# Two-layer trunk: chunked delta-rule mixer, forget-gate attention and convolutional feed-forward

A Trainium2 kernel in Tile, and a series of changes to it. Each change is traced through the code, then its result is given.

The kernel runs an even layer (`rwkv` heads beside a short convolution) and an odd layer (attention with a forget gate), each followed by layer norm and a feed-forward block. The weights of the large projections come in through `load`, are split into a high and a low part by `halves`, and are multiplied on TensorE, mostly into `pg` banks. Each pair of heads is a Python generator `rwkv`, and `pump` advances the generators oldest first, at most three steps per call, so that their small matmuls fall between the large ones. A generator handles four chunks of 64 tokens: it builds `ni`, which is I + N, inverts the 16-row diagonal blocks of I - N on VectorE after a trip through DRAM, couples the blocks on TensorE, and then walks the chunks with the state held in `sv`. Dependencies between accesses to a tile order the engines, and each tag has a fixed number of slots, with four PSUM banks behind `psm`.

## The inputs

The reference program's inputs, by name, type and shape:

~~~text
x: float32 [1, 256, 2048]
ln_g: float32 [2, 2, 2048]
ln_b: float32 [2, 2, 2048]
ev_w_in: float32 [1, 2048, 6432]
ev_mu: float32 [1, 3360]
ev_w0: float32 [1, 1024]
ev_w2: float32 [1, 64, 1024]
ev_a0: float32 [1, 1024]
ev_a2: float32 [1, 64, 1024]
ev_g2: float32 [1, 160, 1024]
ev_k_k: float32 [1, 1024]
ev_k_a: float32 [1, 1024]
ev_r_k: float32 [1, 16, 64]
ev_lnx_g: float32 [1, 1024]
ev_lnx_b: float32 [1, 1024]
ev_v0: float32 [0, 1024]
ev_v1: float32 [0, 1024, 32]
ev_v2: float32 [0, 32, 1024]
ev_conv_w: float32 [1, 3, 1024]
ev_w_out: float32 [1, 2048, 2048]
od_w_in: float32 [1, 2048, 6160]
od_b_f: float32 [1, 16]
od_w_out: float32 [1, 2048, 2048]
ff_w_up: float32 [2, 2048, 11264]
ff_conv_w: float32 [2, 3, 11264]
ff_conv_b: float32 [2, 11264]
ff_w_down: float32 [2, 5632, 2048]
~~~

## The kernel

This version passes the check below. Parts that the changes do not touch are left out, as marked.

~~~python
import math
from contextlib import ExitStack
import numpy as np
import concourse.bass as bass
from concourse import mybir
F32 = mybir.dt.float32
F32R = mybir.dt.float32r
AF = mybir.ActivationFunctionType
ALU = mybir.AluOpType
PSUM = bass.MemoryType.PSUM
P = 128
T = 256
HD = 64
CH = 64
NCK = T // CH
BASE = 16
FH = 128
LN_EPS = 1e-5
GN_EPS = 64e-5
ALPHA = 4 ** 0.25
NEG = -1e30
C_DEC = math.exp(-0.5)
PIECE = 4
CHUNK = 8
NUT, NY, NZ, ND, NRAW, NNI = 1, 2, 1, 1, 4, 3
AHEAD = 3
STEPS = 3
ROWS = 4
WAIT = (2, 4, 6, 22, 4)
FOXW = (4, 2, 2, 15)
ORDER = "rrc"
def even_order(nr, nc):
    n = dict(r=0, c=0)
    o = []
    while n["r"] < nr:
        k = ORDER[len(o) % len(ORDER)]
        o.append((k, n[k]))
        n[k] += 1
    return o + [("c", q) for q in range(n["c"], nc)]
def _cols(w, sel, pad=0):
    a = w[:, sel]
    if pad:
        a = np.concatenate([a, np.zeros((w.shape[0], pad), w.dtype)], axis=1)
    return a
def _wtiles(blocks):
    out = []
    for b in blocks:
        k = b.shape[0] // P
        out.append(b.reshape(k, P, P).transpose(1, 0, 2).reshape(P, k * P))
    return np.ascontiguousarray(np.stack(out))
def _vec(v):
    return v.reshape(-1, P).T
def _constants():
    c = {}
    c["ident"] = np.eye(P, dtype=np.float32)
    blk = np.zeros((P, P), np.float32)
    blk[:64, :64] = 1.0
    blk[64:, 64:] = 1.0
    c["blk"] = blk
    s = np.arange(P)[:, None] % CH
    t = np.arange(CH)[None, :]
    strict = (s < t).astype(np.float32)
    incl = (s <= t).astype(np.float32)
    c["mq"] = np.concatenate([strict, incl, incl, strict], axis=1)
    c["eye"] = (s == t).astype(np.float32)
    c["off"] = (s // BASE > t // BASE).astype(np.float32)
    c["scan"] = np.tile((np.arange(T) % CH != 0).astype(np.float32), (P, 1))
    q = np.arange(P)[:, None]
    k = np.arange(P)[None, :]
    c["caus"] = np.where(k <= q, 0.0, NEG).astype(np.float32)
    return c
def _pack(d):
    offs, parts, o = {}, [], 0
    for n, a in d.items():
        a = np.ascontiguousarray(a)
        assert a.shape[0] == P
        offs[n] = (o, a.shape[1])
        o += a.shape[1]
        parts.append(a)
    return np.ascontiguousarray(np.concatenate(parts, axis=1)), offs
def layout(i):
    i = {n: np.asarray(a) for n, a in i.items()}
    D = i["x"].shape[2]
    KT = D // P
    RW = i["ev_w0"].shape[1]
    NR = RW // P
    CW = i["ev_conv_w"].shape[2]
    NCV = CW // P
    F = i["ff_w_down"].shape[1]
    NF = F // P
    H = i["od_b_f"].shape[1]
# ... lines 92 to 97 left out
    RC = R0 + 288
    bl = [w[:, R0:R0 + 128], w[:, R0 + 128:R0 + 256], np.tile(w[:, R0 + 256:RC], (1, 4))]
    mub = [mu[R0:R0 + 128], mu[R0 + 128:R0 + 256], np.tile(mu[R0 + 256:RC], 4)]
    for kind, p in even_order(NR, NCV):
        for q in range(3):
            if kind == "r":
                sl = slice(q * RW + p * P, q * RW + (p + 1) * P)
                mub.append(mu[sl])
            else:
                o = RC + q * CW + p * P
                sl = slice(o, o + P)
                mub.append(np.zeros(P, mu.dtype))
            bl.append(w[:, sl])
    arr["w_ev"] = _wtiles(bl)
    cut = lambda m: [m[:, j * P:(j + 1) * P] for j in range(m.shape[1] // P)]
# ... lines 113 to 115 left out
    for h in range(H):
        for q in range(3):
            bl.append(w[:, q * D + h * P:q * D + (h + 1) * P])
    arr["w_od"] = _wtiles(bl)
    arr["w_odo"] = _wtiles(cut(i["od_w_out"][0]))
    for l in range(2):
# ... lines 122 to 126 left out
        arr[f"w_dn{l}"] = _wtiles(cut(i["ff_w_down"][l]))
    arr["w2a2"] = np.ascontiguousarray(np.concatenate([i["ev_w2"][0], i["ev_a2"][0]], axis=0))
    g2 = i["ev_g2"][0]
    arr["g2a"] = np.ascontiguousarray(g2[0:P])
    arr["g2b"] = np.tile(g2[P:], (4, 1))
    for l in range(2):
        arr[f"cprm{l}"] = np.ascontiguousarray(np.concatenate(
            [_vec(i["ff_conv_w"][l, t]) for t in range(3)] + [_vec(i["ff_conv_b"][l])], axis=1))
    prm = {}
    for l in range(2):
        for s in range(2):
            prm[f"lg{l}{s}"] = _vec(i["ln_g"][l, s])
            prm[f"lb{l}{s}"] = _vec(i["ln_b"][l, s])
    prm["mu"] = np.stack(mub, axis=1)
    for n in ("w0", "a0", "k_k", "k_a", "lnx_g", "lnx_b"):
        prm[n] = _vec(i["ev_" + n][0])
    prm["r_k"] = _vec(i["ev_r_k"][0].reshape(-1))
    for t in range(3):
        prm[f"sc{t}"] = _vec(i["ev_conv_w"][0, t])
    prm["b_f"] = np.concatenate([i["od_b_f"][0], np.zeros(P - H, np.float32)])[:, None]
    arr["prm"], poff = _pack(prm)
    con = _constants()
    con["one"] = np.ones((P, 1), np.float32)
    con["lneps"] = np.full((P, 1), LN_EPS, np.float32)
    con["gneps"] = np.full((P, 1), GN_EPS, np.float32)
    keep = ("ident", "one", "lneps", "gneps")
    arr["con"], coff = _pack({n: con[n] for n in keep})
    arr["cone"], cfg["eoff"] = _pack({n: v for n, v in con.items() if n not in keep and n != "caus"})
    arr["caus"] = con["caus"]
    cfg["poff"] = poff
    cfg["coff"] = coff
    return arr, cfg
class Trunk:
    def __init__(self, tc, ctx, cfg, a, out):
# ... lines 161 to 163 left out
        self.mp = ctx.enter_context(tc.tile_pool(name="main", bufs=1))
        self.wp = ctx.enter_context(tc.tile_pool(name="wgt", bufs=1))
        self.tp = ctx.enter_context(tc.tile_pool(name="tmp", bufs=1))
        self.pg = ctx.enter_context(tc.tile_pool(name="pg", bufs=4, space=PSUM))
        self.pm = ctx.enter_context(tc.tile_pool(name="pm", bufs=4, space=PSUM))
# ... lines 169 to 171 left out
        self.lead = self.pending = False
    def nm(self, s):
        self.uid += 1
        return f"{s}_{self.uid}"
    def tmp(self, cols=T, dt=F32, tag="tmp", bufs=8):
        return self.tp.tile([P, cols], dt, tag=tag, name=self.nm(tag), bufs=bufs)
    def psm(self):
        return self.pm.tile([P, 512], F32, tag="m", name=self.nm("psm"))
    def act(self, out, in_, func, bias=0.0, scale=1.0, **kw):
        return self.nc.scalar.activation(out=out, in_=in_, func=func, bias=bias, scale=scale, **kw)
    def nle(self, out, in_, func, bias=0.0, scale=1.0, **kw):
        i = self.act(out, in_, func, bias, scale, **kw)
        self.behind(i, self.fence)
        return i
    def behind(self, i, j):
        self.tc.add_manual_dep(i.ins, j.ins.name, mybir.DependencyInfo(
            mybir.DependencyClass.NoSync, mybir.DependencyReason.DATA), reason="table")
    def set_fence(self, after):
        self.fence = self.nc.scalar.preload_act_table_set("natural_log_exp_and_others")
        self.behind(self.fence, after)
    def stt(self, out, in0, scalar, in1, op0, op1):
        return self.nc.vector.scalar_tensor_tensor(out=out, in0=in0, scalar=scalar, in1=in1, op0=op0, op1=op1)
    def tt(self, out, in0, in1, op, eng=None):
        return (eng or self.nc.vector).tensor_tensor(out=out, in0=in0, in1=in1, op=op)
    def split(self, dst, src):
        self.nc.scalar.copy(out=dst[:, 0:T], in_=src)
        self.tt(dst[:, T:2 * T], src, dst[:, 0:T].bitcast(F32), ALU.subtract)
    def load(self, src, cols, view=None):
        raw = self.wp.tile([P, CHUNK * P], F32, tag="raw", name=self.nm("raw"), bufs=NRAW)
        dst = raw[:, 0:cols]
        self.nc.sync.dma_start(out=dst if view is None else view(dst), in_=src)
        return raw
    def halves(self, raw, o, n):
        nc = self.nc
        wh = self.wp.tile([P, PIECE * P], F32R, tag="wh", name=self.nm("wh"), bufs=6)
        wl = self.wp.tile([P, PIECE * P], F32R, tag="wl", name=self.nm("wl"), bufs=6)
        src = raw[:, o * P:(o + n) * P]
        nc.scalar.copy(out=wh[:, 0:n * P], in_=src)
        self.tt(wl[:, 0:n * P], src, wh[:, 0:n * P].bitcast(F32), ALU.subtract)
        return wh, wl
    def mms(self, p, hl, n, k0, xs, K, parts=()):
        nc = self.nc
        def mm(out, lhsT, rhs, start=False, stop=False):
            return nc.tensor.matmul(out, lhsT=lhsT, rhs=rhs, start=start, stop=stop)
        for k in range(n):
            x = xs[k0 + k]
            if k0 + k in parts:
                c = slice(k * P, (k + 1) * P)
                for q, (wh, wl) in zip(p, hl):
                    mm(q[:, 0:T], wh[:, c], x[:, 0:T], start=k0 + k == 0)
                    mm(q[:, T:2 * T], wl[:, c], x[:, 0:T])
                for q, (wh, wl) in zip(p, hl):
                    mm(q[:, T:2 * T], wh[:, c], x[:, T:2 * T])
                continue
            for q, (wh, wl) in zip(p, hl):
# ... lines 227 to 232 left out
    def pump(self):
        self.now += 1
        n = 0
        for g in list(self.gens):
            if g[1] <= self.now:
                self.step(g)
                n += 1
                if n == STEPS:
                    break
    def step(self, g):
        self.lead = True
        try:
            g[1] = self.now + (next(g[0]) or 1)
        except StopIteration:
            self.gens.remove(g)
    def small(self, i):
        if self.lead:
            self.behind(i, self.lastmm)
            if self.lastsm is not None:
                self.behind(i, self.lastsm)
        self.lead = False
        self.lastsm = i
        self.pending = True
        return i
    def bank(self):
        return self.pg.tile([P, 2 * T], F32, tag="g", name=self.nm("psg"))
    def chunk(self, ps, w, j, k0, xs, one=False):
        K = len(xs)
        nk = min(CHUNK, K - k0)
        raw = self.load(w[j, :, k0 * P:(k0 + nk) * P], nk * P)
        for o in range(0, nk, PIECE):
            n = min(PIECE, nk - o)
            hl = self.halves(raw, o, n)
            if not one:
                self.mms([ps], [hl], n, k0 + o, xs, K)
# ... lines 268 to 275 left out
    def gemm(self, w, j, xs, one=False):
        ps = self.bank()
        for k0 in range(0, len(xs), CHUNK):
            self.chunk(ps, w, j, k0, xs, one)
        return ps
    def gemm2(self, w, xs):
        ps = [self.bank(), self.bank()]
        ks = list(range(0, len(xs), CHUNK))
        for j in range(2):
            for k0 in ks[:-1]:
                self.chunk(ps[j], w, j, k0, xs)
        while self.gens:
            self.pump()
        for j in range(2):
            self.chunk(ps[j], w, j, ks[-1], xs)
        return ps
# ... lines 292 to 309 left out
        def piece(k0):
            n = min(4, self.KT - k0)
            hl = []
            for j in (0, 2):
                raw = self.load(w[j:j + 2, :, k0 * P:(k0 + n) * P].rearrange("j p c -> p j c"), 2 * n * P,
                                lambda d: d.rearrange("p (j c) -> p j c", j=2))
                hl += [self.halves(raw, 0, n), self.halves(raw, n, n)]
            return n, hl
# ... lines 318 to 330 left out
    def evac_late(self, ps, out, scale):
        uv = self.tmp(2, tag="uv", bufs=4)
        self.nc.scalar.copy(out=uv, in_=ps[:, T:T + 2])
        self.tt(uv, uv, ps[:, T + 2:T + 4], ALU.add)
        t = self.tmp(tag="ev", bufs=2)
        self.stt(t, self.mean, uv[:, 0:1], ps[:, 0:T], ALU.mult, ALU.subtract)
        self.stt(t, t, -1.0, self.rstd, ALU.mult, ALU.mult)
        if scale is None:
            self.act(out, t, AF.Identity, bias=uv[:, 1:2])
        else:
            self.nc.vector.tensor_scalar(out=out, in0=t, scalar1=uv[:, 1:2], scalar2=scale, op0=ALU.add, op1=ALU.mult)
    def evac(self, ps, out, scale=None):
        if isinstance(ps, tuple):
            return self.evac_late(ps[0], out, scale)
        t = self.tmp(tag="ev", bufs=2)
        if scale is None:
            self.nc.scalar.copy(out=t, in_=ps[:, T:2 * T])
            self.tt(out, ps[:, 0:T], t, ALU.add)
        else:
            self.act(t, ps[:, T:2 * T], AF.Identity, scale=scale)
            self.stt(out, ps[:, 0:T], scale, t, ALU.mult, ALU.add)
    def proj_ln(self, w, xs, l, s, x, wn=None):
        with self.tc.tile_pool(name="z", bufs=1, reuse_waits="tile") as zp:
            return self._proj_ln(zp, w, xs, l, s, x, wn)
    def _proj_ln(self, zp, w, xs, l, s, x, wn):
        nc, KT = self.nc, self.KT
        NS = min(4, KT - 2)
        S = zp.tile([P, 2 * T], F32, tag="lnS", name=self.nm("lnS"), bufs=1)
# ... lines 359 to 362 left out
        if wn is not None:
            gb = zp.tile([P, KT, 4], F32R, tag="gb", name=self.nm("gb"), bufs=1)
# ... lines 365 to 386 left out
        for j in range(KT):
            zj = zp.tile([P, T], F32, tag="z", name=self.nm("z"), bufs=KT)
# ... lines 389 to 398 left out
            if j == NS:
                pt = self.psm()
                nc.tensor.matmul(pt[:, 0:T], lhsT=self.ones_s, rhs=S[:, 0:T], start=True, stop=True)
                shift = zp.tile([P, T], F32, tag="shift", name=self.nm("shift"), bufs=1)
# ... lines 403 to 419 left out
        def rest():
# ... lines 421 to 429 left out
            self.mean = self.mp.tile([P, T], F32, tag="mean", name=self.nm("mean"), bufs=1)
# ... lines 431 to 433 left out
            self.rstd = self.mp.tile([P, T], F32, tag="rstd", name=self.nm("rstd"), bufs=1)
# ... lines 435 to 459 left out
        def hook(k0, n):
            if k0 == 0:
                rest()
            for k in range(k0, k0 + n):
                apply(k, nc.gpsimd)
        first = self.gemm4_late(wn, xp, hook)
        return nx, first
    def xtile(self):
        return self.mp.tile([P, 2 * T + 6], F32R, tag="x", name=self.nm("x"), bufs=self.KT)
    def con(self, n):
        if n in self.cfg["coff"]:
            o, c = self.cfg["coff"][n]
            return self.cn[:, o:o + c]
        o, c = self.cfg["eoff"][n]
        return self.cne[:, o:o + c]
    def prm(self, n):
        o, c = self.cfg["poff"][n]
        return self.pr[:, o:o + c]
    def start(self):
        nc = self.nc
        self.fence = nc.scalar.preload_act_table_set("exp_and_others")
        self.ones = self.mp.tile([P, P], F32, tag="ones", name="ones")
        nc.gpsimd.memset(self.ones, 1.0 / self.cfg["D"])
        self.ones_s = self.mp.tile([P, P], F32, tag="ones_s", name="ones_s")
        nc.gpsimd.memset(self.ones_s, 1.0 / (P * min(4, self.KT - 2)))
        self.pad = []
        for q in range(4):
            t = self.tmp(T + 2, tag=f"pad{q}", bufs=1)
            nc.gpsimd.memset(t[:, 0:2], 0.0)
            self.pad.append(t)
    def constants(self):
        nc, a = self.nc, self.a
        self.pr = self.mp.tile([P, a["prm"].shape[1]], F32, tag="prm", name="prm")
        nc.sync.dma_start(out=self.pr, in_=a["prm"])
        self.cn = self.mp.tile([P, a["con"].shape[1]], F32, tag="con", name="con")
        nc.sync.dma_start(out=self.cn, in_=a["con"])
    def even(self):
        tc, cfg, a = self.tc, self.cfg, self.a
        NR, NCV = cfg["NR"], cfg["NCV"]
        with tc.tile_pool(name="evm", bufs=1, reuse_waits="tile") as mpool:
            x, M = self.even_in(mpool)
            return self.proj_ln(a["w_evo"], M, 0, 0, x, a["w_up0"])
    def even_in(self, mpool):
        tc, nc, cfg, a = self.tc, self.nc, self.cfg, self.a
        NR, NCV, KT = cfg["NR"], cfg["NCV"], self.KT
        w = a["w_ev"]
        with ExitStack() as ctx:
            ep = ctx.enter_context(tc.tile_pool(name="even", bufs=1, reuse_waits="tile"))
            dp = ctx.enter_context(tc.tile_pool(name="evd", bufs=1, space=bass.MemoryType.DRAM))
            def et(shape, tag, bufs=1, dt=F32):
                return ep.tile([P] + shape, dt, tag=tag, name=self.nm(tag), bufs=bufs)
            def mt(dt):
                return mpool.tile([P, 2 * T], dt, tag="M", name=self.nm("M"), bufs=NR + NCV)
            self.et, self.dp = et, dp
            x = []
            def loadx(k0, n):
                raw = self.load(a["xt"][:, k0 * T:(k0 + n) * T], n * T)
                for k in range(n):
                    xt = self.xtile()
                    self.split(xt, raw[:, k * T:(k + 1) * T])
                    x.append(xt)
            first = self.gemm4(w, x, loadx)
            self.constants()
            def const(n):
                t = et([a[n].shape[1]], n)
                nc.sync.dma_start(out=t, in_=a[n])
                return t
            self.cne = const("cone")
            w2a2 = self.load(a["w2a2"], NR * P)
            nmu = et([3 + 3 * (NR + NCV)], "nmu")
            nc.gpsimd.tensor_scalar(out=nmu, in0=self.prm("mu"), scalar1=-1.0, scalar2=1.0, op0=ALU.mult, op1=ALU.add)
            half = {}
            for n, m, o in (("w0", 0.5, 0.0), ("a0", 0.5, 0.0), ("k_a", 0.5, 0.0), ("k_a", -0.5, 1.0)):
                q = n if o == 0.0 else "n" + n
                half[q] = et([NR], "h" + q)
                nc.gpsimd.tensor_scalar(out=half[q], in0=self.prm(n), scalar1=m, scalar2=o, op0=ALU.mult, op1=ALU.add)
            self.half = half
            self.inv = []
            zero = et([2 * CH], "zero")
            nc.gpsimd.memset(zero, 0.0)
            for q in range(2):
                Ld = dp.tile([NCK, P, CH], F32, tag=f"Ld{q}", name=f"Ld{q}")
                Ud = dp.tile([NCK, P, 2, CH], F32, tag=f"Ud{q}", name=f"Ud{q}")
                nc.gpsimd.dma_start(out=Ud.rearrange("c p q t -> p c (q t)"), in_=zero.unsqueeze(1).broadcast_to([P, NCK, 2 * CH]))
                self.inv.append((Ld, Ud))
            npad = [0]
            def padded(ps):
                t = self.pad[npad[0] % 4]
                npad[0] += 1
                self.evac(ps, t[:, 2:T + 2])
                return t
            mu = self.prm("mu")
            def shifted(ps, j, out):
                t = padded(ps)
                q = self.tmp()
                self.act(q, t[:, 2:T + 2], AF.Identity, scale=nmu[:, j:j + 1])
                return self.stt(out, t[:, 1:T + 1], mu[:, j:j + 1], q, ALU.mult, ALU.add)
            L = et([T], "bon", AHEAD)
            shifted(first[0], 0, L)
            self.act(L[0:64], L[0:64], AF.Tanh)
            G = self.tmp(), self.tmp()
            for g, ps, q in zip(G, first[1:3], (1, 2)):
                shifted(ps, q, g)
                self.act(g, g, AF.Tanh, scale=0.5)
                nc.gpsimd.tensor_scalar(out=g, in0=g, scalar1=0.5, scalar2=0.5, op0=ALU.mult, op1=ALU.add)
            Ga = et([2, NCK, CH], "UT", NUT).rearrange("p n c t -> p (n c t)").bitcast(F32R)
            self.split(Ga, G[0])
            Gb = et([NCK, CH], "Y", NY).rearrange("p c t -> p (c t)").bitcast(F32R)
            nc.scalar.copy(out=Gb, in_=G[1])
            for r in (slice(32, 64), slice(96, 128)):
                self.tt(Gb[r], G[1][r], Gb[r].bitcast(F32), ALU.subtract)
            lora, gates = [], []
            def loras():
                yield 2
                for p in range(NR):
                    t = mt(F32)
                    for q, n in enumerate(("w0", "a0")):
                        ps = self.psm()
                        r = slice(q * 64, (q + 1) * 64)
                        self.small(nc.tensor.matmul(ps[:, 0:T], lhsT=w2a2[r, p * P:(p + 1) * P], rhs=L[r], start=True, stop=True))
                        tanh = self.act(t[:, q * T:(q + 1) * T], ps[:, 0:T], AF.Tanh, bias=half[n][:, p:p + 1], scale=0.5)
                    lora.append(t)
                    if p < NR - 1:
                        yield
                self.set_fence(tanh)
                ga = self.load(a["g2a"], NR * P)
                gb = self.load(a["g2b"], NR * P)
                for o in range(0, NR, PIECE):
                    n = min(PIECE, NR - o)
                    gh, gl = self.halves(ga, o, n)
                    bh, bl = self.halves(gb, o, n)
                    nc.gpsimd.tensor_copy(out=bh[64:P, 0:n * P], in_=bl[64:P, 0:n * P].bitcast(F32))
                    yield 2
                    for p in range(n):
                        ps = self.psm()
                        c = slice(p * P, (p + 1) * P)
                        k = [(gh[:, c], Ga[:, 0:T]), (gh[:, c], Ga[:, T:2 * T]), (gl[:, c], Ga[:, 0:T]),
                             (bh[:, c], Gb)]
                        for q, (lhsT, rhs) in enumerate(k):
                            self.small(nc.tensor.matmul(ps[:, 0:T], lhsT=lhsT, rhs=rhs, start=q == 0, stop=q == len(k) - 1))
                        gate = et([T], "gate", NR)
                        nc.scalar.copy(out=gate, in_=ps[:, 0:T])
                        gates.append(gate)
                        yield
            self.gates = gates
            self.gens.append([loras(), 0])
            self.step(self.gens[0])
            M = [None] * (NR + NCV)
            def pair(p, j):
                rkv = []
                for q in range(3):
                    ps = first[3] if j + q == 3 else self.gemm(w, j + q, x)
                    t = et([T], f"rkv{q}", 2)
                    dve = shifted(ps, j + q, t)
                    rkv.append(t)
                return rkv, dve
            def conv(p, j):
                pb, pc, ph = [self.gemm(w, j + q, x) for q in range(3)]
                gb = self.tmp()
                self.evac(pb, gb)
                gc = self.tmp()
                self.evac(pc, gc)
                hh = self.tmp()
                self.evac(ph, hh)
                u = self.pad[npad[0] % 4]
                npad[0] += 1
                dve = self.tt(u[:, 2:T + 2], gc, hh, ALU.mult)
                c = self.tmp()
                self.act(c, u[:, 2:T + 2], AF.Identity, scale=self.prm("sc2")[:, p:p + 1])
                self.stt(c, u[:, 1:T + 1], self.prm("sc1")[:, p:p + 1], c, ALU.mult, ALU.add)
                self.stt(c, u[:, 0:T], self.prm("sc0")[:, p:p + 1], c, ALU.mult, ALU.add)
                self.tt(c, c, gb, ALU.mult)
                M[NR + p] = mt(F32R)
                self.split(M[NR + p], c)
                return dve
            def done(p):
                M[p] = mt(F32R)
                return M[p]
            for n, (kind, p) in enumerate(even_order(NR, NCV)):
                j = 3 + 3 * n
                if kind == "r":
                    rkv = pair(p, j)[0]
                    while len(lora) < NR:
                        self.pump()
                    self.gens.append([self.rwkv(p, rkv, lora[p], done), 0])
                else:
                    conv(p, j)
            while self.gens:
                self.pump()
            return x, M
    def rwkv(self, p, rkv, lora, done):
# ... lines 651 to 653 left out
        HV = (slice(0, 64), slice(64, 128))
        HS = tuple((n, h, HV[1 - n]) for n, h in enumerate(HV))
        def c3(t):
            return t.rearrange("p (c t) -> p c t", c=NCK)
        def mm(out, lhsT, rhs, start=True, stop=True):
            return self.small(nc.tensor.matmul(out, lhsT=lhsT, rhs=rhs, start=start, stop=stop))
        def tr(out, x, h, at=0):
            i = self.con("ident")[h, h]
            if at:
                return mm(out, x, i)
            return self.small(nc.tensor.transpose(out=out, in_=x, identity=i))
        sq = et([T], "etmp", 4)
# ... lines 666 to 669 left out
        cs = et([T], "cs")
        nc.vector.tensor_tensor_scan(out=cs, data0=self.con("scan"), data1=sw, initial=0.0, op0=ALU.mult, op1=ALU.add)
        self.tt(sw, cs, sw, ALU.subtract, nc.gpsimd)
        einc = et([T], "einc")
# ... lines 674 to 680 left out
        self.tt(kf, k, f, ALU.mult, nc.gpsimd)
        yield WAIT[0]
        psn = self.psm()
        mm(psn[:, 0:T], self.con("blk"), sq)
        rn = et([T], "etmp", 4)
        nc.vector.tensor_scalar(out=rn, in0=psn[:, 0:T], scalar1=1e-24, scalar2=None, op0=ALU.max)
# ... lines 687 to 689 left out
        self.stt(kn, k, self.prm("k_k")[:, pc], rn, ALU.mult, ALU.mult)
        ar = et([NCK, 2, CH], "ar", AHEAD)
        bk = et([NCK, 2, CH], "bk")
        for n, h, o in HS:
            self.tt(ar[h, :, 1 - n, :], c3(r[h]), c3(einc[h]), ALU.mult)
            self.tt(bk[h, :, 1 - n, :], c3(kf[h]), c3(einv[h]), ALU.mult)
        for n, h, o in HS:
            self.stt(ar[h, :, n, :], c3(kn[h]), -1.0, c3(eexc[h]), ALU.mult, ALU.mult)
        self.stt(kn, ta, 1.0, kn, ALU.add, ALU.mult)
        for n, h, o in HS:
            self.stt(bk[h, :, n, :], c3(kn[h]), 0.5, c3(einv[h]), ALU.mult, ALU.mult)
        rk = et([T], "etmp", 4)
        self.stt(rk, r, self.prm("r_k")[:, pc], kf, ALU.mult, ALU.mult)
        pend = et([NCK], "pend", AHEAD)
        nc.scalar.copy(out=pend, in_=c3(einc)[:, :, CH - 1])
        yield WAIT[1]
        pm = [self.psm().rearrange("p (c f) -> p c f", c=NCK) for _ in HV]
        for c in range(NCK):
            for n, h, o in HS:
                mm(pm[n][:, c], bk[h, c], ar[h, c])
        eye = self.con("eye").unsqueeze(1).broadcast_to([P, NCK, CH])
        m = []
        ni = et([NCK, CH], "ni", NNI)
        for n, h, o in HS:
            t = et([NCK, 2, CH], f"m{n}", AHEAD)
            mask = self.con("mq")[:, n * 128:n * 128 + 128].unsqueeze(1).broadcast_to([P, NCK, 2 * CH])
            self.tt(t.rearrange("p c q t -> p c (q t)"), pm[n], mask, ALU.mult)
            self.tt(ni[h], t[h, :, n], eye[h], ALU.add, nc.gpsimd)
            nc.gpsimd.tensor_copy(out=t[h, :, n], in_=ar[h, :, n])
            m.append(t)
        Ld, Ud = self.inv[p % 2]
        DQ = nc.sync, nc.scalar
        NB = CH // BASE
        nb = 2 * NCK
        DQ[0].dma_start(out=Ld.rearrange("c p f -> p c f"), in_=ni)
        X = et([2, BASE, BASE], "D", ND)
        lv = Ld.rearrange("c (h b t) (e s) -> b e (c h) t s", h=2, b=NB, e=NB)
        for b in range(NB):
            DQ[0].dma_start(out=X[b * nb:(b + 1) * nb, 0], in_=lv[b, b])
        yield
        sv = et([2, NCK, CH], "sv", AHEAD)
        tok = et([2, NCK, CH], "tok", AHEAD)
        pt = [self.psm() for _ in HV]
        for c in range(NCK):
            cc = slice(c * CH, (c + 1) * CH)
            for n, h, o in HS:
                tr(pt[n][:, cc], bk[h, c].rearrange("p q t -> p (q t)"), h)
            for n, h, o in HS:
                tr(pt[n][o, T + c * CH:T + (c + 1) * CH], v[h, cc], h, o.start)
        for n, h, o in HS:
            nc.scalar.copy(out=tok[:, n].rearrange("p c t -> p (c t)"), in_=pt[n][:, 0:T])
            nc.scalar.copy(out=sv[o, n], in_=c3(pt[n][o, T:2 * T]))
        yield
        psb = self.psm()
        mm(psb[:, 0:T], self.con("blk"), rk)
        bon = et([T], "bon", AHEAD)
        self.tt(bon, psb[:, 0:T], v, ALU.mult)
        self.act(bon, bon, AF.Identity, bias=self.prm("lnx_b")[:, pc])
        yield WAIT[2]
        n = NB * nb
        A = X[0:n, 0]
        for i in range(1, BASE - 1):
            j = BASE - 1 - i
            pr = et([BASE * BASE // 4], "pr", 2)[0:n, 0:i * j].rearrange("p (a b) -> p a b", a=i)
            self.tt(pr, A[:, 0:i, i:i + 1].broadcast_to([n, i, j]), A[:, i:i + 1, i + 1:].broadcast_to([n, i, j]), ALU.mult)
            self.tt(A[:, 0:i, i + 1:], A[:, 0:i, i + 1:], pr, ALU.add)
            if i % ROWS == 0:
                yield
        nc.vector.tensor_copy(out=X[0:n, 1], in_=A.rearrange("p a b -> p b a"))
        uv = Ud.rearrange("c (h b r) q (e t) -> b e (c h) q r t", h=2, b=NB, e=NB)
        for b in range(NB):
            for q in range(2):
                DQ[q].dma_start(out=uv[b, b][:, q], in_=X[b * nb:(b + 1) * nb, q])
        UT = et([2, NCK, CH], "UT", NUT)
        DQ[0].dma_start(out=UT, in_=Ud.rearrange("c p q t -> p q c t"))
        yield WAIT[3]
        psz = self.psm()
        for c in range(NCK):
            for n, h, o in HS:
                mm(psz[h, c * CH:(c + 1) * CH], ni[h, c], UT[h, 1, c])
        Z = ni
        off = self.con("off").unsqueeze(1).broadcast_to([P, NCK, CH])
        self.tt(Z, c3(psz[:, 0:T]), off, ALU.mult)
        yield
        U = UT[:, 0]
        for q in range(NB - 1):
            psu = self.psm()
            for c in range(NCK):
                for n, h, o in HS:
                    mm(psu[h, c * CH:(c + 1) * CH], Z[h, c], U[h, c])
            U = et([NCK, CH], "Y", NY)
            self.tt(U, c3(psu[:, 0:T]), UT[:, 0], ALU.add)
            yield
        pr = self.psm()
        py = pr[:, T:2 * T]
        for c in range(NCK):
            cc = slice(c * CH, (c + 1) * CH)
            for n, h, o in HS:
                q = slice(0, P) if c else o
                mm(pr[h, cc], m[n][q, c, n], sv[q, n, c])
            if c:
                for n, h, o in HS:
                    mm(py[h, cc], ar[h, c, 1 - n], sv[h, n, c], stop=False)
            R = et([HD], "R", 3)
            nc.scalar.copy(out=R, in_=pr[:, cc])
            yield
            psa = self.psm()
            for n, h, o in HS:
                mm(psa[h, 0:64], U[h, c], R[h])
            if 0 < c < NCK - 1:
                ps = self.psm()
                for n, h, o in HS:
                    mm(ps[h, 0:64], self.con("ident")[h, h], sv[h, n, c], stop=False)
            for n, h, o in HS:
                nc.scalar.copy(out=sv[h, n, c], in_=psa[h, 0:64])
            yield
            if c == 0:
                ps = self.psm()
            if c < NCK - 1:
                for n, h, o in HS:
                    mm(ps[h, 0:64], tok[:, n, c], sv[:, n, c], start=c == 0)
            for n, h, o in HS:
                mm(py[h, cc], m[n][:, c, 1 - n], sv[:, n, c], start=c == 0)
            if c < NCK - 1:
                for n, h, o in HS:
                    nc.scalar.mul(out=sv[h, n, c + 1], in_=ps[h, 0:64], mul=pend[h, c:c + 1])
                yield
        def bc(t):
            return t.unsqueeze(2).broadcast_to([P, NCK, CH])
        AX = mybir.AxisListType.X
        y = et([NCK, CH], "y", 2)
        nc.scalar.copy(out=y, in_=c3(py))
        st = et([2, NCK], "gst", 2)
        nc.vector.tensor_reduce(out=st[:, 0], in_=y, axis=AX, op=ALU.add)
        nc.vector.tensor_scalar(out=st[:, 0], in0=st[:, 0], scalar1=1.0 / HD, scalar2=None, op0=ALU.mult)
        self.tt(y, y, bc(st[:, 0]), ALU.subtract)
        sq = et([NCK, CH], "etmp", 4)
        self.act(sq, y, AF.Square)
        nc.vector.tensor_reduce(out=st[:, 1], in_=sq, axis=AX, op=ALU.add)
        self.nle(st[:, 1], st[:, 1], AF.Ln, bias=self.con("gneps"), scale=1.0 / HD)
        self.nle(st[:, 1], st[:, 1], AF.Exp, scale=-0.5)
        self.tt(y, y, bc(st[:, 1]), ALU.mult)
        yield WAIT[4]
        pst = self.psm()
        for c in range(NCK):
            for n, h, o in HS:
                tr(pst[h, c * CH:(c + 1) * CH], y[h, c], h, h.start)
        yt = et([T], "etmp", 4)
# ... lines 838 to 840 left out
    def odd(self, x, first):
        tc, nc, cfg, a = self.tc, self.nc, self.cfg, self.a
        H = cfg["H"]
        w = a["w_od"]
        sc = FH ** -0.5
        with ExitStack() as mctx:
            mpool = mctx.enter_context(tc.tile_pool(name="odm", bufs=1, reuse_waits="tile"))
            M = [mpool.tile([P, 2 * T], F32R, tag="M", name=self.nm("M"), bufs=H) for _ in range(H)]
            with self.tc.tile_pool(name="odd", bufs=1, reuse_waits="tile") as op:
                self.odd_in(x, first, M, op)
                return self.proj_ln(a["w_odo"], M, 1, 0, x, a["w_up1"])
    def odd_in(self, x, first, M, op):
        tc, nc, cfg, a = self.tc, self.nc, self.cfg, self.a
        H = cfg["H"]
        w = a["w_od"]
        sc = FH ** -0.5
        with ExitStack() as ctx:
            dp = ctx.enter_context(tc.tile_pool(name="oddd", bufs=1, space=bass.MemoryType.DRAM))
            def ot(shape, tag, bufs, dt=F32):
                return op.tile([P] + shape, dt, tag=tag, name=self.nm(tag), bufs=bufs)
# ... lines 861 to 868 left out
            self.nle(e, e, AF.Exp, scale=-1.0)
            self.nle(e, e, AF.Ln, bias=self.con("one")[0:H])
            self.stt(f, f, 0.0, e, ALU.min, ALU.subtract)
            on = ot([T], "on", 1)[0:H]
# ... lines 873 to 877 left out
            cd = dp.tile([H, T], F32, tag="cd", name="cd")
            nc.sync.dma_start(out=cd, in_=ncum)
            B = ot([H, T], "B", 1)
            nc.sync.dma_start(out=B.rearrange("p h t -> p (h t)"),
                                in_=cd.rearrange("h t -> (h t)").unsqueeze(0).broadcast_to([P, H * T]))
            pq = self.psm()
            for q in range(2):
                nc.tensor.matmul(pq[:, q * H:(q + 1) * H], lhsT=cum[:, q * P:(q + 1) * P],
                                 rhs=self.con("ident")[0:H, 0:H], start=True, stop=True)
            cq = ot([2, H], "cq", 1)
            nc.scalar.copy(out=cq.rearrange("p a h -> p (a h)"), in_=pq[:, 0:2 * H])
            def head(h, qT, kT, vs):
# ... lines 890 to 916 left out
                V = ot([T], "V", 2)
# ... lines 918 to 929 left out
            def column(j):
                return first[j] if j < 4 else self.gemm(w, j, x)
# ... lines 932 to 943 left out
    def ffn(self, x, grp, l):
        tc, nc, cfg, a = self.tc, self.nc, self.cfg, self.a
        NF = cfg["NF"]
        w = a[f"w_up{l}"]
        with ExitStack() as ctx:
            fp = ctx.enter_context(tc.tile_pool(name="ffn", bufs=1, reuse_waits="tile"))
            pad = self.pad
            cpr = fp.tile([P, 8 * NF], F32, tag="cpr", name=self.nm("cpr"))
# ... lines 952 to 954 left out
            def post(f, ps):
# ... lines 956 to 968 left out
                ht = fp.tile([P, 2 * T], F32R, tag="h", name=self.nm("h"), bufs=NF)
# ... lines 970 to 982 left out
def build(tc, cfg, a, out):
    with ExitStack() as ctx:
        t = Trunk(tc, ctx, cfg, a, out)
        t.start()
        t.ffn(*t.odd(*t.ffn(*t.even(), 0)), 1)
def kernel(**inputs):
# ... lines 989 to 994 left out
    for n, v in arr.items():
        arrays[f"in_{n}_dram"] = v
        a[n] = nc.dram_tensor(f"in_{n}_dram", v.shape, mybir.dt.from_np(v.dtype), kind="ExternalInput").ap()
    out = nc.dram_tensor("out_0_dram", (cfg["KT"], P, T), F32, kind="ExternalOutput").ap()
# ... lines 999 to 1004 left out
~~~

## The check

Each version is built for the chip and then run in the instruction-level simulator with its race detector on. The run must end, and the outputs must be finite and agree with the reference within bounds. A version can fail by a data race (a PSUM bank conflict among them), a semaphore race, a deadlock, NaN or inf, wrong values, a read of memory that it has not written, or a refusal by the build. The simulator fills memory that was never written with NaN and refuses most reads of bytes that still belong to an earlier tile. Tile gives a tile its slot at its first write; tiles of one tag take their slots in the order in which the code first writes them, while other ready work may be reordered; a deadlock over slots is found when the kernel is built.

## Change 1, to the kernel above

~~~diff
--- before.py
+++ after.py
@@ -22,8 +22,8 @@
 C_DEC = math.exp(-0.5)
 PIECE = 4
 CHUNK = 8
-NUT, NY, NZ, ND, NRAW, NNI = 1, 2, 1, 1, 4, 3
 AHEAD = 3
+EVERY = 1
 STEPS = 3
 ROWS = 4
 WAIT = (2, 4, 6, 22, 4)
@@ -63,7 +63,13 @@
     incl = (s <= t).astype(np.float32)
     c["mq"] = np.concatenate([strict, incl, incl, strict], axis=1)
     c["eye"] = (s == t).astype(np.float32)
-    c["off"] = (s // BASE > t // BASE).astype(np.float32)
+    lv = []
+    b = BASE
+    while b < CH:
+        m = (s // (2 * b) == t // (2 * b)) & ((s // b) % 2 == 1) & ((t // b) % 2 == 0)
+        lv.append(m.astype(np.float32) + c["eye"])
+        b *= 2
+    c["lev"] = np.concatenate(lv, axis=1)
     c["scan"] = np.tile((np.arange(T) % CH != 0).astype(np.float32), (P, 1))
     q = np.arange(P)[:, None]
     k = np.arange(P)[None, :]
@@ -197,7 +203,7 @@
         self.nc.scalar.copy(out=dst[:, 0:T], in_=src)
         self.tt(dst[:, T:2 * T], src, dst[:, 0:T].bitcast(F32), ALU.subtract)
     def load(self, src, cols, view=None):
-        raw = self.wp.tile([P, CHUNK * P], F32, tag="raw", name=self.nm("raw"), bufs=NRAW)
+        raw = self.wp.tile([P, CHUNK * P], F32, tag="raw", name=self.nm("raw"), bufs=4)
         dst = raw[:, 0:cols]
         self.nc.sync.dma_start(out=dst if view is None else view(dst), in_=src)
         return raw
@@ -562,9 +568,9 @@
                 shifted(ps, q, g)
                 self.act(g, g, AF.Tanh, scale=0.5)
                 nc.gpsimd.tensor_scalar(out=g, in0=g, scalar1=0.5, scalar2=0.5, op0=ALU.mult, op1=ALU.add)
-            Ga = et([2, NCK, CH], "UT", NUT).rearrange("p n c t -> p (n c t)").bitcast(F32R)
+            Ga = et([2, NCK, CH], "UT", 3).rearrange("p n c t -> p (n c t)").bitcast(F32R)
             self.split(Ga, G[0])
-            Gb = et([NCK, CH], "Y", NY).rearrange("p c t -> p (c t)").bitcast(F32R)
+            Gb = et([NCK, CH], "Y", 2).rearrange("p c t -> p (c t)").bitcast(F32R)
             nc.scalar.copy(out=Gb, in_=G[1])
             for r in (slice(32, 64), slice(96, 128)):
                 self.tt(Gb[r], G[1][r], Gb[r].bitcast(F32), ALU.subtract)
@@ -615,11 +621,11 @@
                 return rkv, dve
             def conv(p, j):
                 pb, pc, ph = [self.gemm(w, j + q, x) for q in range(3)]
-                gb = self.tmp()
+                gb = et([T], "gb", 1)
                 self.evac(pb, gb)
-                gc = self.tmp()
+                gc = et([T], "gc", 1)
                 self.evac(pc, gc)
-                hh = self.tmp()
+                hh = et([T], "hh", 1)
                 self.evac(ph, hh)
                 u = self.pad[npad[0] % 4]
                 npad[0] += 1
@@ -709,7 +715,7 @@
                 mm(pm[n][:, c], bk[h, c], ar[h, c])
         eye = self.con("eye").unsqueeze(1).broadcast_to([P, NCK, CH])
         m = []
-        ni = et([NCK, CH], "ni", NNI)
+        ni = et([NCK, CH], "ni", AHEAD)
         for n, h, o in HS:
             t = et([NCK, 2, CH], f"m{n}", AHEAD)
             mask = self.con("mq")[:, n * 128:n * 128 + 128].unsqueeze(1).broadcast_to([P, NCK, 2 * CH])
@@ -722,7 +728,7 @@
         NB = CH // BASE
         nb = 2 * NCK
         DQ[0].dma_start(out=Ld.rearrange("c p f -> p c f"), in_=ni)
-        X = et([2, BASE, BASE], "D", ND)
+        X = et([2, BASE, BASE], "D", 2)
         lv = Ld.rearrange("c (h b t) (e s) -> b e (c h) t s", h=2, b=NB, e=NB)
         for b in range(NB):
             DQ[0].dma_start(out=X[b * nb:(b + 1) * nb, 0], in_=lv[b, b])
@@ -760,26 +766,32 @@
         for b in range(NB):
             for q in range(2):
                 DQ[q].dma_start(out=uv[b, b][:, q], in_=X[b * nb:(b + 1) * nb, q])
-        UT = et([2, NCK, CH], "UT", NUT)
+        UT = et([2, NCK, CH], "UT", 3)
         DQ[0].dma_start(out=UT, in_=Ud.rearrange("c p q t -> p q c t"))
         yield WAIT[3]
-        psz = self.psm()
-        for c in range(NCK):
-            for n, h, o in HS:
-                mm(psz[h, c * CH:(c + 1) * CH], ni[h, c], UT[h, 1, c])
-        Z = ni
-        off = self.con("off").unsqueeze(1).broadcast_to([P, NCK, CH])
-        self.tt(Z, c3(psz[:, 0:T]), off, ALU.mult)
-        yield
-        U = UT[:, 0]
-        for q in range(NB - 1):
+        b, lv = BASE, 0
+        while b < CH:
+            psy = self.psm()
+            for c in range(NCK):
+                for n, h, o in HS:
+                    mm(psy[h, c * CH:(c + 1) * CH], ni[h, c], UT[h, 1, c])
+            Y = et([NCK, CH], "Y", 2)
+            lev = self.con("lev")[:, lv * CH:(lv + 1) * CH].unsqueeze(1).broadcast_to([P, NCK, CH])
+            self.tt(Y, c3(psy[:, 0:T]), lev, ALU.mult)
+            yield
+            n = 2 if 2 * b < CH else 1
             psu = self.psm()
             for c in range(NCK):
-                for n, h, o in HS:
-                    mm(psu[h, c * CH:(c + 1) * CH], Z[h, c], U[h, c])
-            U = et([NCK, CH], "Y", NY)
-            self.tt(U, c3(psu[:, 0:T]), UT[:, 0], ALU.add)
+                for _, h, o in HS:
+                    mm(psu[h, c * CH:(c + 1) * CH], Y[h, c], UT[h, 0, c])
+                if n == 2:
+                    for _, h, o in HS:
+                        mm(psu[h, T + c * CH:T + (c + 1) * CH], UT[h, 0, c], Y[h, c])
+            UT = et([2, NCK, CH], "UT", 3)
+            nc.scalar.copy(out=UT[:, 0:n].rearrange("p n c t -> p (n c t)"), in_=psu[:, 0:n * T])
             yield
+            b *= 2
+            lv += 1
         pr = self.psm()
         py = pr[:, T:2 * T]
         for c in range(NCK):
@@ -795,7 +807,7 @@
             yield
             psa = self.psm()
             for n, h, o in HS:
-                mm(psa[h, 0:64], U[h, c], R[h])
+                mm(psa[h, 0:64], UT[h, 0, c], R[h])
             if 0 < c < NCK - 1:
                 ps = self.psm()
                 for n, h, o in HS:
~~~

The change replaces the repeated `Z` and `U` products with a level-by-level combination of `UT` and a `lev`-masked `Y`, and alters several buffer counts and the tiles used in `conv`. Two things are to be checked: whether the last `UT[:, 0]` equals the full inverse that `psa` needs, and whether each new `UT` tile gets one of three slots while several `rwkv` generators are in progress.

`UT[:, 0]` arrives as D, the inverses of the four 16-row diagonal blocks of I - N; `UT[:, 1]` is its transpose and `ni` is I + N. A matmul computes `lhsT.T @ rhs` (the Trainium skill, "TensorE: Matmul & The Clock Gate"), so `psy` is D(I + N) transposed. `lev` keeps its unit diagonal and the block joining each pair. `psu[:, 0:T]` becomes D + D·N·D on the pair, the exact two-block inverse, and columns 256 to 511 its transpose. With `b` = 16, then 32, `UT[:, 0]` reaches 64 rows. The `psu` loops bind `_`, so `n` survives; the last `UT[:, 1]` is never read.

Each level reads the old `UT` before writing the next, so a generator holds one slot. Four yields replace four, which keeps the interleaving that builds with `AHEAD` = 3. `m0`, with three slots, is written before `UT` and last read after the last `psa`. A fourth generator's `UT` depends on its own `m0`, which waits for the oldest generator, so three slots serve three holders.

Verdict: it passes the check.

Result: the version passed the check.

## Change 2, to the kernel above

~~~diff
--- before.py
+++ after.py
@@ -22,11 +22,10 @@
 C_DEC = math.exp(-0.5)
 PIECE = 4
 CHUNK = 8
-NUT, NY, NZ, ND, NRAW, NNI = 1, 2, 1, 1, 4, 3
-AHEAD = 3
+AHEAD = 4
 STEPS = 3
 ROWS = 4
-WAIT = (2, 4, 6, 22, 4)
+WAIT = (2, 4, 7, 18, 4)
 FOXW = (4, 2, 2, 15)
 ORDER = "rrc"
 def even_order(nr, nc):
@@ -61,7 +60,7 @@
     t = np.arange(CH)[None, :]
     strict = (s < t).astype(np.float32)
     incl = (s <= t).astype(np.float32)
-    c["mq"] = np.concatenate([strict, incl, incl, strict], axis=1)
+    c["mq"] = np.concatenate([strict, incl, strict], axis=1)
     c["eye"] = (s == t).astype(np.float32)
     c["off"] = (s // BASE > t // BASE).astype(np.float32)
     c["scan"] = np.tile((np.arange(T) % CH != 0).astype(np.float32), (P, 1))
@@ -189,6 +188,8 @@
     def set_fence(self, after):
         self.fence = self.nc.scalar.preload_act_table_set("natural_log_exp_and_others")
         self.behind(self.fence, after)
+    def ahead(self):
+        return self.tc.high_priority(offset=200)
     def stt(self, out, in0, scalar, in1, op0, op1):
         return self.nc.vector.scalar_tensor_tensor(out=out, in0=in0, scalar=scalar, in1=in1, op0=op0, op1=op1)
     def tt(self, out, in0, in1, op, eng=None):
@@ -197,7 +198,7 @@
         self.nc.scalar.copy(out=dst[:, 0:T], in_=src)
         self.tt(dst[:, T:2 * T], src, dst[:, 0:T].bitcast(F32), ALU.subtract)
     def load(self, src, cols, view=None):
-        raw = self.wp.tile([P, CHUNK * P], F32, tag="raw", name=self.nm("raw"), bufs=NRAW)
+        raw = self.wp.tile([P, CHUNK * P], F32, tag="raw", name=self.nm("raw"), bufs=4)
         dst = raw[:, 0:cols]
         self.nc.sync.dma_start(out=dst if view is None else view(dst), in_=src)
         return raw
@@ -535,7 +536,7 @@
                 nc.gpsimd.tensor_scalar(out=half[q], in0=self.prm(n), scalar1=m, scalar2=o, op0=ALU.mult, op1=ALU.add)
             self.half = half
             self.inv = []
-            zero = et([2 * CH], "zero")
+            zero = self.tmp()[:, 0:2 * CH]
             nc.gpsimd.memset(zero, 0.0)
             for q in range(2):
                 Ld = dp.tile([NCK, P, CH], F32, tag=f"Ld{q}", name=f"Ld{q}")
@@ -562,9 +563,9 @@
                 shifted(ps, q, g)
                 self.act(g, g, AF.Tanh, scale=0.5)
                 nc.gpsimd.tensor_scalar(out=g, in0=g, scalar1=0.5, scalar2=0.5, op0=ALU.mult, op1=ALU.add)
-            Ga = et([2, NCK, CH], "UT", NUT).rearrange("p n c t -> p (n c t)").bitcast(F32R)
+            Ga = et([2, NCK, CH], "UT", 2).rearrange("p n c t -> p (n c t)").bitcast(F32R)
             self.split(Ga, G[0])
-            Gb = et([NCK, CH], "Y", NY).rearrange("p c t -> p (c t)").bitcast(F32R)
+            Gb = et([NCK, CH], "Y", 2).rearrange("p c t -> p (c t)").bitcast(F32R)
             nc.scalar.copy(out=Gb, in_=G[1])
             for r in (slice(32, 64), slice(96, 128)):
                 self.tt(Gb[r], G[1][r], Gb[r].bitcast(F32), ALU.subtract)
@@ -709,10 +710,10 @@
                 mm(pm[n][:, c], bk[h, c], ar[h, c])
         eye = self.con("eye").unsqueeze(1).broadcast_to([P, NCK, CH])
         m = []
-        ni = et([NCK, CH], "ni", NNI)
+        ni = et([NCK, CH], "ni", 3)
         for n, h, o in HS:
             t = et([NCK, 2, CH], f"m{n}", AHEAD)
-            mask = self.con("mq")[:, n * 128:n * 128 + 128].unsqueeze(1).broadcast_to([P, NCK, 2 * CH])
+            mask = self.con("mq")[:, n * CH:(n + 2) * CH].unsqueeze(1).broadcast_to([P, NCK, 2 * CH])
             self.tt(t.rearrange("p c q t -> p c (q t)"), pm[n], mask, ALU.mult)
             self.tt(ni[h], t[h, :, n], eye[h], ALU.add, nc.gpsimd)
             nc.gpsimd.tensor_copy(out=t[h, :, n], in_=ar[h, :, n])
@@ -722,7 +723,7 @@
         NB = CH // BASE
         nb = 2 * NCK
         DQ[0].dma_start(out=Ld.rearrange("c p f -> p c f"), in_=ni)
-        X = et([2, BASE, BASE], "D", ND)
+        X = et([2, BASE, BASE], "D", 1)
         lv = Ld.rearrange("c (h b t) (e s) -> b e (c h) t s", h=2, b=NB, e=NB)
         for b in range(NB):
             DQ[0].dma_start(out=X[b * nb:(b + 1) * nb, 0], in_=lv[b, b])
@@ -760,7 +761,7 @@
         for b in range(NB):
             for q in range(2):
                 DQ[q].dma_start(out=uv[b, b][:, q], in_=X[b * nb:(b + 1) * nb, q])
-        UT = et([2, NCK, CH], "UT", NUT)
+        UT = et([2, NCK, CH], "UT", 2)
         DQ[0].dma_start(out=UT, in_=Ud.rearrange("c p q t -> p q c t"))
         yield WAIT[3]
         psz = self.psm()
@@ -769,7 +770,8 @@
                 mm(psz[h, c * CH:(c + 1) * CH], ni[h, c], UT[h, 1, c])
         Z = ni
         off = self.con("off").unsqueeze(1).broadcast_to([P, NCK, CH])
-        self.tt(Z, c3(psz[:, 0:T]), off, ALU.mult)
+        with self.ahead():
+            self.tt(Z, c3(psz[:, 0:T]), off, ALU.mult)
         yield
         U = UT[:, 0]
         for q in range(NB - 1):
@@ -777,8 +779,9 @@
             for c in range(NCK):
                 for n, h, o in HS:
                     mm(psu[h, c * CH:(c + 1) * CH], Z[h, c], U[h, c])
-            U = et([NCK, CH], "Y", NY)
-            self.tt(U, c3(psu[:, 0:T]), UT[:, 0], ALU.add)
+            U = et([NCK, CH], "Y", 2)
+            with self.ahead():
+                self.tt(U, c3(psu[:, 0:T]), UT[:, 0], ALU.add)
             yield
         pr = self.psm()
         py = pr[:, T:2 * T]
@@ -791,7 +794,8 @@
                 for n, h, o in HS:
                     mm(py[h, cc], ar[h, c, 1 - n], sv[h, n, c], stop=False)
             R = et([HD], "R", 3)
-            nc.scalar.copy(out=R, in_=pr[:, cc])
+            with self.ahead():
+                nc.scalar.copy(out=R, in_=pr[:, cc])
             yield
             psa = self.psm()
             for n, h, o in HS:
@@ -801,7 +805,8 @@
                 for n, h, o in HS:
                     mm(ps[h, 0:64], self.con("ident")[h, h], sv[h, n, c], stop=False)
             for n, h, o in HS:
-                nc.scalar.copy(out=sv[h, n, c], in_=psa[h, 0:64])
+                with self.ahead():
+                    nc.scalar.copy(out=sv[h, n, c], in_=psa[h, 0:64])
             yield
             if c == 0:
                 ps = self.psm()
@@ -812,12 +817,13 @@
                 mm(py[h, cc], m[n][:, c, 1 - n], sv[:, n, c], start=c == 0)
             if c < NCK - 1:
                 for n, h, o in HS:
-                    nc.scalar.mul(out=sv[h, n, c + 1], in_=ps[h, 0:64], mul=pend[h, c:c + 1])
+                    with self.ahead():
+                        nc.scalar.mul(out=sv[h, n, c + 1], in_=ps[h, 0:64], mul=pend[h, c:c + 1])
                 yield
         def bc(t):
             return t.unsqueeze(2).broadcast_to([P, NCK, CH])
         AX = mybir.AxisListType.X
-        y = et([NCK, CH], "y", 2)
+        y = et([NCK, CH], "y", 1)
         nc.scalar.copy(out=y, in_=c3(py))
         st = et([2, NCK], "gst", 2)
         nc.vector.tensor_reduce(out=st[:, 0], in_=y, axis=AX, op=ALU.add)
~~~

The change raises `AHEAD` to 4, packs `mq` into three blocks, moves `zero` to a `tmp` tile, adjusts waits and buffer counts, and raises the priority of several PSUM evacuations. Two things are to be checked: whether both slices of `mq` give the masks that `pm[0]` and `pm[1]` need, and whether the prioritised writes and the `UT` and `y` slots admit a schedule without circular waits.

`mq` is now `strict`, `incl`, `strict`, 64 columns each. For `n` = 0 `mask` takes columns 0 to 127, strict then incl; for `n` = 1 it takes 64 to 191, incl then strict. `ar[h, :, n]` is built from `kn` and `ar[h, :, 1 - n]` from `r`, so block `n` of `pm[n]` needs strict and block `1 - n` inclusive. Both slices give that.

`self.ahead()` wraps evacuations whose inputs are coded earlier. It changes rank among ready work, not a dependency or a tag's order of first writes. All `rwkv` generators follow the same waits and `pump` steps the oldest first, so a younger one never overtakes.

`UT` has two slots and one tile per generator. A waiting `UT` DMA delays its own readers, 18 ticks on, which are coded after the older `U` sums that free the slot. The single `y` is freed by the transposes after `WAIT[4]`, which need nothing from a younger `y`. Both waits point from younger to older, so neither closes a circle; `ni`, `D`, `Y` and `psm` keep their counts, and `UT` and the `AHEAD` tags gain a slot.

Verdict: it passes the check.

Result: the version passed the check.

## Change 3, to the kernel above

~~~diff
--- before.py
+++ after.py
@@ -709,10 +709,10 @@
                 mm(pm[n][:, c], bk[h, c], ar[h, c])
         eye = self.con("eye").unsqueeze(1).broadcast_to([P, NCK, CH])
         m = []
-        ni = et([NCK, CH], "ni", NNI)
+        ni = et([NCK, CH], "ni", 3)
         for n, h, o in HS:
             t = et([NCK, 2, CH], f"m{n}", AHEAD)
-            mask = self.con("mq")[:, n * 128:n * 128 + 128].unsqueeze(1).broadcast_to([P, NCK, 2 * CH])
+            mask = self.con("mq")[:, n * CH:(n + 2) * CH].unsqueeze(1).broadcast_to([P, NCK, 2 * CH])
             self.tt(t.rearrange("p c q t -> p c (q t)"), pm[n], mask, ALU.mult)
             self.tt(ni[h], t[h, :, n], eye[h], ALU.add, nc.gpsimd)
             nc.gpsimd.tensor_copy(out=t[h, :, n], in_=ar[h, :, n])
@@ -722,7 +722,7 @@
         NB = CH // BASE
         nb = 2 * NCK
         DQ[0].dma_start(out=Ld.rearrange("c p f -> p c f"), in_=ni)
-        X = et([2, BASE, BASE], "D", ND)
+        X = et([2, BASE, BASE], "D", 1)
         lv = Ld.rearrange("c (h b t) (e s) -> b e (c h) t s", h=2, b=NB, e=NB)
         for b in range(NB):
             DQ[0].dma_start(out=X[b * nb:(b + 1) * nb, 0], in_=lv[b, b])
~~~

The change writes the buffer counts of `ni` and `X` as literals and takes the `mq` mask from columns `n * CH` to `(n + 2) * CH`. Two things are to be checked: whether those columns of `mq` hold the masks that each `pm[n]` needs, and whether `ni` and `X` have enough slots for the `rwkv` generators in progress.

`mq` is four blocks of 64 columns: `strict`, `incl`, `incl`, `strict`. For `n` = 0 the slice is columns 0 to 127, strict then incl. For `n` = 1 it is columns 64 to 191, incl and incl. Block `n` of `pm[n]` comes from `ar[h, :, n]`, built from `kn`, and needs the strict mask; for `n` = 1 its diagonal now survives. `self.tt(ni[h], t[h, :, n], eye[h], ALU.add, nc.gpsimd)` then leaves 1 plus a product on the diagonal of `ni[64:128]`, where 1 belongs.

The elimination updates only `A[:, 0:i, i + 1:]`, above the diagonal, so the bad diagonal passes through `X` and `Ud` into `UT` and `U`. Rows 0 to 63 of `m[1][:, c, 1]` keep their diagonal too, so `pr` adds each token's own value where only earlier tokens belong.

`NNI` is 3 and `ND` is 1, so the literals leave every slot count unchanged. The build is unaffected, and the heads on partitions 64 to 127 give finite, wrong outputs.

Verdict: it gives wrong values.

Result: the version gave wrong values.

~~~text
output 0 (1, 256, 2048): relative error 2.006e-01 (under 2e-2 is asked for); farthest at (0, 89, 178): 0.4375530481338501 for 1.5267794132232666
~~~

## Change 4, on top of change 2

~~~diff
--- before.py
+++ after.py
@@ -794,8 +794,7 @@
                 for n, h, o in HS:
                     mm(py[h, cc], ar[h, c, 1 - n], sv[h, n, c], stop=False)
             R = et([HD], "R", 3)
-            with self.ahead():
-                nc.scalar.copy(out=R, in_=pr[:, cc])
+            nc.scalar.copy(out=R, in_=pr[:, cc])
             yield
             psa = self.psm()
             for n, h, o in HS:
@@ -805,8 +804,7 @@
                 for n, h, o in HS:
                     mm(ps[h, 0:64], self.con("ident")[h, h], sv[h, n, c], stop=False)
             for n, h, o in HS:
-                with self.ahead():
-                    nc.scalar.copy(out=sv[h, n, c], in_=psa[h, 0:64])
+                nc.scalar.copy(out=sv[h, n, c], in_=psa[h, 0:64])
             yield
             if c == 0:
                 ps = self.psm()
~~~

The change returns the copies from `pr` into `R` and from `psa` into `sv` to normal priority, leaving the other evacuations inside `self.ahead()`. Two things are to be checked: whether every matmul that reads the old `sv[h, n, c]` finishes before the copy from `psa` overwrites it, and whether the mixed priorities let `R` and the `psm` tiles obtain their slots without a circular wait.

For `c` = 1 and 2 the old `sv[h, n, c]` is read by three matmuls: into `pr` with `q = slice(0, P)`, into `py` with `ar[h, c, 1 - n]`, and into `ps` with `ident`. For `c` = 3 only the first two exist, and for `c` = 0 none, since `q` is `o`. All are coded before the copy from `psa`, which therefore carries a write-after-read wait on each. Priority ranks ready instructions and removes no wait, so the copy still follows them.

`R` has three slots and a generator holds one: written from `pr[:, cc]`, read by two `psa` matmuls in the next step. Of four `psm` banks a generator in this loop holds at most `pr`, `psa` and `ps`. Tiles of a tag are first written in code order, so a freed slot belongs to the next tile in the code, whatever the ranks. Tiles, counts, readers and yields equal those of the version it starts from, which builds. Rank adds no edge, so no circle can close.

Verdict: it passes the check.

Result: the version passed the check.

## Change 5, on top of change 4

~~~diff
--- before.py
+++ after.py
@@ -798,13 +798,14 @@
             yield
             psa = self.psm()
             for n, h, o in HS:
-                mm(psa[h, 0:64], U[h, c], R[h])
+                mm(psa[h, 0:64], UT[h, 0, c], R[h])
             if 0 < c < NCK - 1:
                 ps = self.psm()
                 for n, h, o in HS:
                     mm(ps[h, 0:64], self.con("ident")[h, h], sv[h, n, c], stop=False)
             for n, h, o in HS:
-                nc.scalar.copy(out=sv[h, n, c], in_=psa[h, 0:64])
+                with self.ahead():
+                    nc.scalar.copy(out=sv[h, n, c], in_=psa[h, 0:64])
             yield
             if c == 0:
                 ps = self.psm()
~~~

The change makes the `psa` matmul take `UT[h, 0, c]` in place of `U[h, c]` and puts the copy from `psa` into `sv` at raised priority. Two things are to be checked: whether the raised copy into `sv[h, n, c]` follows every read of its old value, and whether `UT[:, 0]` at that point holds the matrix by which `R` must be multiplied.

The old `sv[h, n, c]` is read by the matmuls into `pr` and `py` for `c` above 0, and into `ps` for `c` = 1 and 2, all coded before the copy. The copy keeps its write-after-read wait on each, and `self.ahead()` only ranks it among ready work. It lands after the reads.

`UT` is loaded from `Ud`, which was filled with `zero` and then written only at `uv[b, b]` for `b` = 0 to 3. `UT[:, 0]` therefore holds four 16 by 16 inverses on the diagonal of each 64 by 64 matrix and zeros elsewhere. The three rounds over `psu` add the blocks that couple them, but put the sums in new `Y` tiles named `U`; nothing writes `UT` again.

`mm(psa[h, 0:64], UT[h, 0, c], R[h])` thus drops all six coupling blocks. In every chunk tokens 16 to 63 lose the corrections from earlier blocks. The result enters `sv[h, n, c]`, then `py` and, through `tok`, the next state, so the output is finite and wrong.

Verdict: it gives wrong values.

Result: the version gave wrong values.

~~~text
output 0 (1, 256, 2048): relative error 1.051e-01 (under 2e-2 is asked for); farthest at (0, 252, 1629): -1.2412687540054321 for -0.5054917335510254
~~~
